# A change to a kernel

A Trainium2 kernel in Tile for eight cores. Each change is traced through the code before it is run; then its result is given, and at the end why.

## The inputs

From the reference program:

~~~python
D_MODEL = 1024
BATCH = 1
SEQ = 1024
DEPTH = 2
GRID_W = 64
CTX_LEN = 256
N_MIXERS = 4
ATT_HEADS = 8
ATT_DK = 64
ATT_DV = 2 * ATT_DK
ATT_QK_WIDTH = ATT_HEADS * 2 * ATT_DK
ATT_WIDTH = ATT_HEADS * ATT_DV
Q_BLOCK = 128
ROPE_BASE = 10000.0
CONF_WIDTH = D_MODEL
CONF_KW = 31
SC_WIDTH = D_MODEL
SC_KW = 3
POOL_WIDTH = D_MODEL
POOL_WINDOWS = (2, 4, 8, 16)
POOL_GROUP = POOL_WIDTH // len(POOL_WINDOWS)
DEEPNORM_ALPHA = (2 * DEPTH) ** 0.25
DEEPNORM_BETA = (8 * DEPTH) ** -0.25
LN_EPS = 1e-5
kernel_name = "hybrid_interleaved_diffusion_block"
_drawn_inputs = setup_float32
def setup_float32(seed: int = 0) -> dict:
    key = jax.random.key(0)
    ks = iter(jax.random.split(key, 64))
    nrm = lambda shape, s: jax.random.normal(next(ks), shape, jnp.float32) * s
    nA, nB, nC, nD = (_layers_of_kind(k) for k in range(N_MIXERS))
    D = D_MODEL
    return {
        "x": nrm((BATCH, SEQ, D), 1.0),
        "c": nrm((BATCH, D), 1.0),
        "ctx": nrm((BATCH, CTX_LEN, D), 1.0),
        "c_ctx": nrm((D,), 1.0),
        "mod_w": nrm((DEPTH, D, 3 * D), D ** -0.5),
        "mod_b": nrm((DEPTH, 3 * D), 0.02),
        "ln_g": 1.0 + nrm((DEPTH, D), 0.05),
        "ln_b": nrm((DEPTH, D), 0.02),
        "attn_w_in": nrm((nA, D, 2 * ATT_QK_WIDTH + 2 * ATT_WIDTH), D ** -0.5),
        "attn_w_out": nrm((nA, ATT_WIDTH, D), ATT_WIDTH ** -0.5 * DEEPNORM_BETA),
        "attn_lambda_q1": nrm((nA, ATT_DK), 0.1),
        "attn_lambda_k1": nrm((nA, ATT_DK), 0.1),
        "attn_lambda_q2": nrm((nA, ATT_DK), 0.1),
        "attn_lambda_k2": nrm((nA, ATT_DK), 0.1),
        "attn_subln_g": 1.0 + nrm((nA, ATT_DV), 0.05),
        "conf_w_in": nrm((nB, D, 3 * CONF_WIDTH), D ** -0.5),
        "conf_dw_w": nrm((nB, CONF_KW, CONF_WIDTH), CONF_KW ** -0.5),
        "conf_dw_b": nrm((nB, CONF_WIDTH), 0.02),
        "conf_ln_g": 1.0 + nrm((nB, CONF_WIDTH), 0.05),
        "conf_ln_b": nrm((nB, CONF_WIDTH), 0.02),
        "conf_w_out": nrm((nB, CONF_WIDTH, D), CONF_WIDTH ** -0.5 * DEEPNORM_BETA),
        "sc_w_in": nrm((nC, D, 4 * SC_WIDTH), D ** -0.5),
        "sc_conv_w": nrm((nC, SC_KW, SC_WIDTH), SC_KW ** -0.5),
        "sc_w_out": nrm((nC, SC_WIDTH, D), SC_WIDTH ** -0.5 * DEEPNORM_BETA),
        "pool_w_in": nrm((nD, D, 2 * POOL_WIDTH), D ** -0.5),
        "pool_w_group": nrm((nD, len(POOL_WINDOWS), POOL_GROUP, POOL_GROUP), POOL_GROUP ** -0.5),
        "pool_scale": 1.0 + nrm((nD, POOL_WIDTH), 0.1),
        "pool_w_out": nrm((nD, POOL_WIDTH, D), POOL_WIDTH ** -0.5 * DEEPNORM_BETA),
    }
def setup_float32(seed=0):
    import zlib
    import numpy as np
    out = dict(_drawn_inputs(seed))
    spreads = {}
    factors = {'mod_b': 5.643,
     'attn_lambda_q1': 200.0,
     'attn_lambda_q2': 45.952,
     'attn_lambda_k2': 23.464,
     'attn_subln_g': 8.0,
     'conf_dw_b': 8.0,
     'conf_ln_g': 8.0,
     'conf_ln_b': 29.984}
    for name, (base, spread) in spreads.items():
        noise = np.random.default_rng([zlib.crc32(name.encode()), seed]).standard_normal(out[name].shape)
        drawn = base * np.exp(spread * noise) if base else spread * noise
        out[name] = __import__('jax').numpy.asarray(drawn.astype(out[name].dtype))
    for name, factor in factors.items():
        out[name] = (out[name] * factor).astype(out[name].dtype)
    return out
def setup_inputs():
    return {k: jnp.asarray(v).astype(jnp.bfloat16) for k, v in setup_float32(0).items()}
~~~

## The kernel

This version passes the check below. Parts that the changes do not touch are left out, as marked.

~~~python
import math
import numpy as np
import ml_dtypes
import concourse.bass as bass
from concourse import mybir
from concourse.masks import make_identity
from concourse.libnrt import logical_to_physical_core_id, get_dma_mask_from_physical
BF = mybir.dt.bfloat16
F32 = mybir.dt.float32
AF = mybir.ActivationFunctionType
OP = mybir.AluOpType
AX = mybir.AxisListType
G = [list(range(8))]
W8 = ("core_a", "core_b", "hbm")
ALPHA = math.sqrt(2.0)
EPS = 1e-5
LR_LO, LR_HI = math.exp(-60.0), math.exp(60.0)
NSUM = 2048
def input_shard_spec():
    return {
        "x": (None, W8, None),
        "ctx": (None, W8, None),
        "c": (None, W8),
        "c_ctx": (W8,),
        "mod_w": (None, W8, None),
        "conf_dw_w": (None, None, W8),
        "conf_dw_b": (None, W8),
    }
def _consts():
# ... lines 30 to 34 left out
    ang = np.concatenate([ar, ar, ac, ac], -1).astype(np.float32)
    cos = np.concatenate([np.cos(ang).T] * 2, 0)
    sin = np.concatenate([np.sin(ang).T] * 2, 0)
    rm = np.zeros((128, 128), np.float32)
# ... lines 39 to 50 left out
    cb = np.concatenate([rm, e4, msk, sel], 1).astype(bf)
    return cb, cos.astype(bf), sin.astype(bf)
def kernel(tc, ins, outs):
    nc = tc.nc
# ... lines 55 to 60 left out
    with tc.sbuf_pool(name="sb", bufs=1) as sb, tc.sbuf_pool(name="wk", bufs=2) as wk, \
            tc.psum_pool(name="ps", bufs=1) as pp, \
            tc.manual_schedule(engines={mybir.EngineType.PE, mybir.EngineType.DVE, mybir.EngineType.Activation}):
        def S(shape, dt, name, tag=None):
            return sb.tile(shape, dt, name=name, tag=tag or name)
        def big():
            return pp.tile([128, 1024], F32, name="big", tag="big", bufs=2)
        def av(name):
            return pp.tile([128, 512], F32, name=name, tag="av", bufs=3)
        pre = [True]
        def misc(shape, dt):
            if pre[0]:
                return pp.tile(shape, dt, name="avm", tag="av", bufs=3)
            return pp.tile(shape, dt, name="misc", tag="misc", bufs=1)
# ... lines 75 to 87 left out
        ld(out=co[:], in_=ins["ctx"][0])
        ld(out=mbr[:], in_=ins["mod_b"].rearrange("l (i p) -> (l i) p", p=128))
        wact = S([1, 1], F32, "wact")
        nc.scalar.activation(wact[:], warm[0:1, 0:1], AF.Tanh)
        ident_t = S([128, 128], BF, "ident")
        make_identity(nc, ident_t[:])
        ident = ident_t[:]
        onesb_t = S([128, 128], BF, "onesb")
        onesf_t = S([128, 128], F32, "onesf")
        nc.gpsimd.memset(onesb_t[:], 1.0)
        nc.gpsimd.memset(onesf_t[:], 1.0)
        onesb, onesf = onesb_t[:], onesf_t[:]
        def fill(n):
            fp_ = pp.tile([128, 512], F32, name="fill", tag="misc", bufs=1)
            for _ in range(n):
                nc.tensor.matmul(fp_[:], lhsT=warm[:, 0:128], rhs=warm[:], start=True, stop=True)
        fill(5)
        def fill_big(n):
            fp_ = big()
            for _ in range(n):
                nc.tensor.matmul(fp_[:, 0:512], lhsT=warm[:, 0:128], rhs=warm[:], start=True, stop=True)
        wi = ins["attn_w_in"][0].rearrange("(k p) n -> p k n", p=128)
        wvz = S([128, 8, 256], BF, "wvz")
        wa = [S([128, 8, 128], BF, f"wa{j}") for j in range(2)]
        ld(out=wa[0][:], in_=wi[:, :, bass.ds(pid * 128, 128)])
        rm = cb[:, 0:128]
        e4 = cb[:, 128:160]
        msk = cb[0:32, 160:164]
        sel = cb[0:32, 164:172]
        mm = nc.tensor.matmul
        negh = S([128, 1], F32, "negh")
        nc.gpsimd.memset(negh[:], -0.5)
        inv = S([128, 1], BF, "inv")
        nc.gpsimd.memset(inv[:], 1.0 / 1024)
        def tr(o, i, idn):
            mm(o, lhsT=i, rhs=idn, start=True, stop=True, is_transpose=True)
        xT = S([128, 8, 128], BF, "xT")
        cxT = S([128, 8, 32], BF, "cxT")
        def xtr(j):
            tps = pp.tile([128, 2, 128], BF, name="tps", tag="av", bufs=3)
            for i in range(2):
                k = 2 * j + i
                tr(tps[:, i, :], xo[:, 128 * k:128 * k + 128], ident)
            nc.vector.tensor_copy(xT[:, 2 * j:2 * j + 2, :], tps[:])
        xtr(0)
        cth = S([128, 2], F32, "cth")
        nc.scalar.activation(cth[:], ccol[:], AF.Tanh, scale=0.5)
        chf = S([128, 2], F32, "chf")
        csl = S([128, 2], BF, "csl")
        nc.vector.tensor_scalar_mul(chf[:], ccol[:], 0.5)
        nc.vector.scalar_tensor_tensor(csl[:], cth[:], 1.0, chf[:], op0=OP.add, op1=OP.mult)
        xal = S([128, 4, 8, 2, 128], BF, "xal", "xal")
        xall = [xal[:, j] for j in range(4)]
        cal = S([128, 8, 8, 32], BF, "cal")
        def modpart(n, mw, mps, w):
            for i in range(n):
                last = mm(mps[:, i * w:i * w + w], lhsT=mw[:, 128 * i:128 * i + 128], rhs=csl[:, 0:w], start=(i == 0), stop=True,
                          skip_group_check=True)
            return last
        xtr(1)
        xtr(2)
        xtr(3)
        fill(1)
        mps0 = misc([128, 32], F32)
        colev = modpart(16, mw0, mps0, 2)
        col0 = S([128, 32], F32, "mcol0")
        nc.vector.tensor_copy(col0[:], mps0[:])
        cps_ = pp.tile([128, 8, 32], BF, name="ctps", tag="av", bufs=3)
        for k in range(8):
            tr(cps_[:, k, :], co[:, 128 * k:128 * k + 128], ident[0:32, 0:32])
        nc.vector.tensor_copy(cxT[:], cps_[:])
        mbp = misc([128, 48], BF)
        tr(mbp[:], mbr[:], ident[0:48, 0:48])
        mbc = S([128, 48], F32, "mbc")
        nc.vector.tensor_copy(mbc[:], mbp[:])
        for l in range(2):
            nc.vector.tensor_scalar_add(mbc[:, 24 * l + 8:24 * l + 16], mbc[:, 24 * l + 8:24 * l + 16], 1.0)
        fill(4)
        mcp0 = S([128, 8, 32], F32, "mcp0")
        with tc.collective(replica_groups=G, shared_outs=[xal[:], cal[:], mcp0[:]], sems=6) as cc:
            def agx(j):
                return cc.remote_dma_broadcast_einops(xall[j], xT[:, 2 * j:2 * j + 2, :], remote_sem=cc.sems[j],
                                                      repeat="R p k f -> S p R k f")
            n0 = agx(0)
            nr = cc.remote_dma_broadcast_einops(mcp0[:], col0[:], remote_sem=cc.sems[4], repeat="R p f -> S p R f")
            n1, n2, n3 = agx(1), agx(2), agx(3)
            n4 = cc.remote_dma_broadcast_einops(cal[:], cxT[:], remote_sem=cc.sems[5], repeat="R p k f -> S p R k f")
            cc.wait_inc(cc.sems[0], n0, acquire=[xall[0]])
            fence0 = cc.wait_inc(cc.sems[4], nr, acquire=[mcp0[:]])
            cc.wait_inc(cc.sems[1], n1, acquire=[xall[1]])
            cc.wait_inc(cc.sems[2], n2, acquire=[xall[2]])
            cc.wait_inc(cc.sems[3], n3, acquire=[xall[3]])
            fence1 = cc.wait_inc(cc.sems[5], n4, acquire=[cal[:]])
        def after(inst, fence):
            tc.add_manual_dep(inst.ins, fence.ins.name, mybir.DependencyInfo(mybir.DependencyClass.Sync, mybir.DependencyReason.DATA))
        def ldl(fence, **kw):
            after(nc.sync.dma_start(**kw), fence)
        ldl(colev, out=wa[1][:], in_=wi[:, :, bass.ds(pid * 128 + 1024, 128)])
        cos = S([128, 1024], BF, "cos")
        sin = S([128, 1024], BF, "sin")
        mwg = S([128, 1024], BF, "mwg", "mw")
        lq = S([64, 4], BF, "lq")
        sg = S([128, 1], BF, "sg")
        ldl(fence0, out=cb[:], in_=d_cb[:])
        ldl(fence0, out=cos[:], in_=d_cos[:])
        ldl(fence0, out=sin[:], in_=d_sin[:])
        ldl(fence0, out=wvz[:, :, 0:128], in_=wi[:, :, bass.ds(pid * 128 + 2048, 128)])
        ldl(fence0, out=mwg[:], in_=ins["mod_w"][0, :, 2048:3072])
        ldl(fence0, out=wvz[:, :, 128:256], in_=wi[:, :, bass.ds(pid * 128 + 3072, 128)])
        for j, n in enumerate(["attn_lambda_q1", "attn_lambda_k1", "attn_lambda_q2", "attn_lambda_k2"]):
            ldl(fence0, out=lq[:, j:j + 1], in_=ins[n].rearrange("o p -> p o"))
        ldl(fence0, out=sg[:], in_=ins["attn_subln_g"].rearrange("o p -> p o"))
        W = {}
        wc = []
        rowb = []
        def modsum(dst, src, bias):
            nc.vector.tensor_reduce(dst, src, axis=AX.X, op=OP.add)
            nc.vector.tensor_add(dst, dst, bias)
        def misc1(shape, dt):
            return pp.tile(shape, dt, name="misc", tag="misc", bufs=1)
        def gate_diag(l, g):
            gc = S([128, 8], F32, f"gatec{l}")
            nc.vector.tensor_scalar_mul(gc[:], g, 1.0 / ALPHA)
            gd = S([128, 8, 128], BF, f"gated{l}", "gated")
            for k in range(8):
                nc.vector.tensor_scalar_mul(gd[:, k, :], ident, gc[:, k:k + 1])
            W["gd", l] = gd
            W["gr", l] = S([128, 1024], BF, f"gater{l}", "gater")
        def gate_mm(l, h):
            ps = misc1([128, 512], F32)
            mm(ps[:], lhsT=onesb, rhs=W["gd", l][:, 4 * h:4 * h + 4, :].rearrange("p a b -> p (a b)"), start=True, stop=True)
            W["gps", l, h] = ps
        def gate_ev(l, h):
            nc.vector.tensor_copy(W["gr", l][:, 512 * h:512 * h + 512], W["gps", l, h][:])
        mc0 = S([128, 16, 2], F32, "mc0")
        modsum(mc0[:], mcp0[:].rearrange("p r (i w) -> p i w r", w=2), mbc[:, 0:16].unsqueeze(2).to_broadcast([128, 16, 2]))
        hx = [S([128, 1024], BF, f"hx{k}") for k in range(8)]
        hc = [S([128, 256], BF, f"hc{k}") for k in range(8)]
        qT = S([128, 1024], BF, "qT")
        kT = S([128, 1280], BF, "kT")
        qk0 = [big(), big()]
        qk1 = [av("qps1"), av("kps1")]
        def mod_x(k):
            xa = xall[k // 2]
            nc.vector.tensor_scalar(hx[k][:].rearrange("p (r f) -> p r f", r=8), xa[:, :, k % 2, 0:128],
                                    mc0[:, 8 + k, 0:1], mc0[:, k, 0:1], op0=OP.mult, op1=OP.add)
        def mod_c(k):
            nc.scalar.activation(hc[k][:].rearrange("p (r f) -> p r f", r=8), cal[:, :, k, :], AF.Identity,
                                 scale=mc0[:, 8 + k, 1:2], bias=mc0[:, k, 1:2])
        def proj(dst, w, h, kk):
            for k in kk:
                mm(dst[:, 0:512], lhsT=wa[w][:, k, :], rhs=hx[k][:, 512 * h:512 * h + 512], start=(k == 0), stop=(k == 7))
        qb = {}
        def evac(which, h):
            t = wk.tile([128, 512], BF, name="qb", bufs=4)
            src = (qk0, qk1)[h][which]
            nc.scalar.copy(t[:], src[:, 0:512])
            t1 = wk.tile([128, 512], BF, name="t1", bufs=4)
            (nc.vector if h == 0 else nc.gpsimd).tensor_tensor(out=t1[:], in0=t[:], in1=cos[:, 512 * h:512 * h + 512], op=OP.mult)
            qb[which, h] = t, t1
        def rope_mm(which, h, ps):
            mm(ps, lhsT=rm, rhs=qb[which, h][0][:], start=True, stop=True)
            qb[which, h] += (ps, wk.tile([128, 512], BF, name="t2"))
        def rope_sin(which, h):
            _, t1, ps, t2 = qb[which, h]
            nc.vector.tensor_mul(t2[:], ps, sin[:, 512 * h:512 * h + 512])
        def rope_add(which, h):
            _, t1, ps, t2 = qb[which, h]
            nc.vector.tensor_add((qT, kT)[which][:, 512 * h:512 * h + 512], t1[:], t2[:])
        for j in range(3):
            for k in (2 * j, 2 * j + 1):
                mod_x(k)
            for k in (2 * j, 2 * j + 1):
                proj(qk0[0], 0, 0, (k,))
                proj(qk1[0], 0, 1, (k,))
            for k in (2 * j, 2 * j + 1):
                proj(qk0[1], 1, 0, (k,))
                proj(qk1[1], 1, 1, (k,))
        for k in (6, 7):
            mod_x(k)
        for k in range(8):
            mod_c(k)
        kk = (6, 7)
        proj(qk0[0], 0, 0, kk)
        proj(qk0[1], 1, 0, kk)
        evac(0, 0)
        evac(1, 0)
        proj(qk1[1], 1, 1, kk)
        rope_mm(0, 0, qk0[0][:, 512:1024])
        proj(qk1[0], 0, 1, kk)
        evac(1, 1)
        evac(0, 1)
        rope_mm(1, 0, qk0[1][:, 512:1024])
        rope_sin(0, 0)
        rope_sin(1, 0)
        rope_add(0, 0)
        rope_add(1, 0)
        vts = [S([128, 129], BF, f"vt{t}") for t in range(10)]
        for t in range(10):
            nc.gpsimd.memset(vts[t][:, 128:129], 1.0)
        gz = S([128, 8, 128], F32, "gz")
        def pv(t, ps=None):
            ps = ps or misc1([128, 128], F32)[:]
            for k in range(8):
                mm(ps, lhsT=hx[k][:, 128 * t:128 * t + 128], rhs=wvz[:, k, 0:128], start=(k == 0), stop=(k == 7))
            nc.vector.tensor_copy(vts[t][:, 0:128], ps)
        def pz_mm(t, ps):
            for i in range(2):
                for k in range(8):
                    mm(ps[:, i, :], lhsT=hx[k][:, 128 * (t + i):128 * (t + i) + 128], rhs=wvz[:, k, 128:256],
                       start=(k == 0), stop=(k == 7))
        def pz_th(ps):
            th = wk.tile([128, 2, 128], F32, name="thz", bufs=2)
            nc.scalar.activation(th[:], ps, AF.Tanh, scale=0.5)
            return th
        def pz_gz(t, ps, th):
            nc.vector.scalar_tensor_tensor(gz[:, t:t + 2, :], th[:], 1.0, ps, op0=OP.add, op1=OP.mult)
        def pz(t):
            ps = misc1([128, 2, 128], F32)
            pz_mm(t, ps)
            pz_gz(t, ps[:], pz_th(ps[:]))
        def vctx():
            ps = misc1([128, 256], F32)
            for i in range(2):
                for k in range(8):
                    mm(ps[:, 128 * i:128 * i + 128], lhsT=hc[k][:, 128 * i:128 * i + 128], rhs=wvz[:, k, 0:128],
                       start=(k == 0), stop=(k == 7))
            for i in range(2):
                nc.vector.tensor_copy(vts[8 + i][:, 0:128], ps[:, 128 * i:128 * i + 128])
        def rsqrt_(dst, var, eps):
            n = dst.shape[1]
            ve = wk.tile([128, 4], F32, name="ve")
            nc.vector.tensor_scalar_add(ve[:, 0:n], var, eps)
            nc.gpsimd.tensor_tensor(out=dst, in0=ve[:, 0:n], in1=negh[:].to_broadcast([128, n]), op=OP.pow)
        def fold_sg():
            sgc = S([128, 1], F32, "sgc")
            nc.vector.tensor_scalar_mul(sgc[:], sg[:], 0.4)
            nc.vector.tensor_scalar_mul(W["gr", 0][:], W["gr", 0][:], sgc[:])
        def prep_lambda():
            lpf = S([64, 2], F32, "lpf")
            nc.vector.tensor_mul(lpf[:, 0:1], lq[:, 0:1], lq[:, 1:2])
            nc.vector.tensor_mul(lpf[:, 1:2], lq[:, 2:3], lq[:, 3:4])
            lps = misc1([128, 2], F32)
            mm(lps[:], lhsT=onesf[0:64, :], rhs=lpf[:], start=True, stop=True)
            le = S([128, 2], F32, "le")
            lsb = S([128, 2], F32, "lsb")
            nc.vector.tensor_copy(lsb[:], lps[:])
            nc.scalar.activation(le[:], lsb[:], AF.Exp)
            nlam = S([128, 1], F32, "nlam")
            nc.vector.scalar_tensor_tensor(nlam[:], le[:, 1:2], -0.2, le[:, 0:1], op0=OP.add, op1=OP.subtract)
            W["nlam"] = nlam
        def prep_vec():
            vps = misc1([128, 33], BF)
            tr(vps[:], vrow[:], ident[0:33, 0:33])
            vcol = S([128, 33], F32, "vcol")
            nc.vector.tensor_copy(vcol[:], vps[:])
            W["vcol"] = vcol
        def prep_mod1():
            mc1 = S([128, 24], F32, "mc1")
            modsum(mc1[:], mcp1[:].rearrange("p r i -> p i r"), mbc[:, 24:48])
            vcol = W["vcol"]
            acol = S([128, 8], F32, "acol")
            bcol = S([128, 8], F32, "bcol")
            nc.vector.tensor_mul(acol[:], vcol[:, 16:24], mc1[:, 8:16])
            nc.vector.tensor_mul(bcol[:], vcol[:, 24:32], mc1[:, 8:16])
            nc.vector.tensor_add(bcol[:], bcol[:], mc1[:, 0:8])
            W["acol"], W["bcol"] = acol, bcol
            gate_diag(1, mc1[:, 16:24])
        def prep_conv():
            wrep = S([32, 4, 4, 32], BF, "wrep")
            nc.vector.tensor_tensor(out=wrep[:], in0=wcr[:].rearrange("p (g c) -> p g c", g=4).unsqueeze(2).to_broadcast([32, 4, 4, 32]),
                                    in1=msk.unsqueeze(1).unsqueeze(3).to_broadcast([32, 4, 4, 32]), op=OP.mult)
            W["wrep"] = wrep
        def prep_conv2():
            wrep = W["wrep"]
            wps = misc1([128, 32], F32)
            for g in range(4):
                mm(wps[:, 8 * g:8 * g + 8], lhsT=wrep[:, g].rearrange("p s c -> p (s c)"), rhs=sel, start=True, stop=True)
            wcol = S([128, 32], BF, "wcol")
            nc.vector.tensor_copy(wcol[:], wps[:])
            w4 = S([128, 32, 32], BF, "w4")
            nc.gpsimd.tensor_tensor(out=w4[:], in0=wcol[:].unsqueeze(2).to_broadcast([128, 32, 32]),
                                    in1=e4.unsqueeze(1).to_broadcast([128, 32, 32]), op=OP.mult)
            W["w4"] = w4
        def gfold(l, key, ks):
            def f():
                w = wo if l == 0 else W["wco"]
                for k in ks:
                    nc.vector.tensor_mul(w[:, k, :], w[:, k, :], W["gr", l][:])
            return f
        kcps = misc1([128, 256], F32)
        for k in range(8):
            mm(kcps[:], lhsT=wa[1][:, k, :], rhs=hc[k][:], start=(k == 0), stop=(k == 7))
        nc.scalar.copy(kT[:, 1024:1280], kcps[:])
        gmp = misc1([128, 8], F32)
# ... lines 383 to 411 left out
        def gate0_sum():
            g0 = S([128, 8], F32, "g0")
            modsum(g0[:], gcp[:].rearrange("p r i -> p i r"), mbc[:, 16:24])
            gate_diag(0, g0[:])
        rope_mm(1, 1, av("rk1")[:])
        rope_mm(0, 1, av("rq1")[:])
        rope_sin(1, 1)
        rope_sin(0, 1)
        pv(0)
        pre[0] = False
# ... lines 422 to 427 left out
        def score(s):
            qh, kt = s // 10, s % 10
            sp = big()
            ks = slice(128 * kt, 128 * kt + 128)
            for m in range(2):
                hp = slice(64 * m, 64 * m + 64)
                mm(sp[:, 512 * m:512 * m + 512], lhsT=kT[hp, ks], rhs=qT[hp, 512 * qh:512 * qh + 512], start=True, stop=True)
            p = wk.tile([128, 1024], BF, name="pexp", bufs=4)
            nc.scalar.activation(p[:], sp[:], AF.Exp, scale=0.125)
            pts[s] = p
        def slot(b, i):
            q, m = i // 2, i % 2
            bank, c = (m, q) if q < 3 else (2, m)
            return b[bank][:, 129 * c:129 * c + 129]
        def attend(s):
            qh, kt = s // 10, s % 10
            if kt == 0:
                accs[qh] = [av(f"acc{b}") for b in range(3)]
            p = pts[s]
            for i in range(8):
                c0 = 512 * (i % 2) + 128 * (i // 2)
                mm(slot(accs[qh], i), lhsT=p[:, c0:c0 + 128], rhs=vts[kt][:], start=(kt == 0 and i in (0, 1, 6)),
                   stop=(kt == 9), skip_group_check=True)
        def NB(b):
            return 3 if b < 2 else 2
        def view(acc, b):
            return acc[b][:, 0:129 * NB(b)].rearrange("p (a c) -> p a c", c=129)
        def rows(qh):
            lr = lrs[:, 8 * qh:8 * qh + 8]
            lr2 = lr.rearrange("p (m q) -> p m q", m=2)
            for b, dst in enumerate((lr[:, 0:3], lr[:, 4:7], lr2[:, :, 3])):
                nc.vector.reciprocal(dst, view(accs[qh], b)[:, :, 128])
            lm = S([128, 4], F32, f"lm{qh}")
            nc.vector.tensor_scalar_mul(lm[:], lr[:, 4:8], W["nlam"][:])
            return lr, lm
        def diag_dg(qh):
            W["dg"] = wk.tile([128, 4, 128], BF, name="dg", bufs=1)
            for i in range(4):
                nc.vector.tensor_scalar_mul(W["dg"][:, i, :], ident, rs[:, 4 * qh + i:4 * qh + i + 1])
        def diag_t(qh, ptiles, copies):
            for i in range(4):
                t = ptiles[i // 2]
                mm(t[:, 128 * (i % 2):128 * (i % 2) + 128], lhsT=og[:, 4 * qh + i, :], rhs=W["dg"][:, i, :], start=True, stop=True)
            for j in range(2):
                copies[j](yT[:, 4 * qh + 2 * j:4 * qh + 2 * j + 2, :].rearrange("p a b -> p (a b)"), ptiles[j])
        def load_silu():
            t = wk.tile([1, 1], F32, name="wact2")
            nc.scalar.activation(t[:], warm[0:1, 0:1], AF.Silu)
        def combine(qh):
            lr, lm = rows(qh)
            if qh == 1:
                W["pz", 4] = misc1([128, 2, 128], F32)
                W["pz", 6] = zt[0][:, 512:768].rearrange("p (a b) -> p a b", a=2)
                pz_mm(4, W["pz", 4])
                inr = S([128, 16], F32, "inr")
                nc.vector.tensor_scalar(inr[:], lrs[:], LR_HI, None, op0=OP.is_lt)
                cnt = S([128, 1], F32, "cnt")
                nc.vector.scalar_tensor_tensor(inr[:], lrs[:], LR_LO, inr[:], op0=OP.is_gt, op1=OP.mult, accum_out=cnt[:])
                W["gps"] = zt[0][0:1, 0:1]
                mm(W["gps"], lhsT=cnt[:], rhs=onesf[:, 0:1], start=True, stop=True)
                pz_mm(6, W["pz", 6])
            W["o", qh] = S([128, 4, 128], F32, f"o{qh}")
            for i in range(4):
                t0 = wk.tile([128, 128], F32, name="t0", bufs=4)
                nc.scalar.activation(t0[:], slot(accs[qh], 2 * i)[:, 0:128], AF.Copy, scale=lr[:, i:i + 1])
                nc.vector.scalar_tensor_tensor(W["o", qh][:, i, :], slot(accs[qh], 2 * i + 1)[:, 0:128], lm[:, i:i + 1], t0[:],
                                               op0=OP.mult, op1=OP.add)
        def sumsq(qh, i, act=False):
            if i == 0:
                W["ss", qh] = S([128, 4], F32, f"ss{qh}")
            o = W["o", qh][:, i, :]
            jk = wk.tile([128, 128], F32, name="jk")
            if act:
                nc.scalar.activation(jk[:], o, AF.Square, scale=1.0 / math.sqrt(512.0), accum_out=W["ss", qh][:, i:i + 1])
            else:
                nc.vector.scalar_tensor_tensor(jk[:], o, 1.0 / (512 if qh else 128), o, op0=OP.mult, op1=OP.mult,
                                               accum_out=W["ss", qh][:, i:i + 1])
        def gated(qh, i, e):
            e.tensor_tensor(out=og[:, 4 * qh + i, :], in0=W["o", qh][:, i, :], in1=gz[:, 4 * qh + i, :], op=OP.mult)
        def post0b():
            for i in range(4):
                sumsq(0, i)
            rsqrt_(rs[:, 0:4], W["ss", 0][:], EPS)
            for i in range(4):
                gated(0, i, nc.gpsimd)
        def post0c():
            pt = misc1([128, 512], F32)
            diag_t(0, (pt[:, 0:256], pt[:, 256:512]), (nc.vector.tensor_copy, nc.vector.tensor_copy))
        def safe_attention():
            qz = S([128, 2, 128], BF, "qz", "jk0")
            nc.vector.memset(qz[:], 0.0)
            with tc.For_i(0, 8) as qt:
                for m in range(2):
                    hp = slice(64 * m, 64 * m + 64)
                    nc.vector.tensor_copy(qz[hp, m, :], qT[hp, bass.ds(qt * 128, 128)])
                ls = wk.tile([128, 4], F32, name="ls")
                mx = wk.tile([128, 4], F32, name="mxs")
                acc = av("sacc")
                for m in range(2):
                    sa, sc = big(), big()
                    q = qz[:, m, :]
                    mm(sa[:, 0:512], lhsT=q, rhs=kT[:, 0:512], start=True, stop=True)
                    mm(sa[:, 512:1024], lhsT=q, rhs=kT[:, 512:1024], start=True, stop=True)
                    mm(sc[:, 0:256], lhsT=q, rhs=kT[:, 1024:1280], start=True, stop=True)
                    nc.vector.tensor_reduce(mx[:, 0:1], sa[:], axis=AX.X, op=OP.max)
                    nc.vector.tensor_reduce(mx[:, 1:2], sc[:, 0:256], axis=AX.X, op=OP.max)
                    nc.vector.tensor_tensor(out=mx[:, 2:3], in0=mx[:, 0:1], in1=mx[:, 1:2], op=OP.max)
                    nc.vector.tensor_scalar_mul(mx[:, 3:4], mx[:, 2:3], -0.125)
                    pa = wk.tile([128, 1024], BF, name="pa", tag="pexp", bufs=4)
                    pb = wk.tile([128, 1024], BF, name="pb", tag="pexp", bufs=4)
                    nc.scalar.activation(pa[:], sa[:], AF.Exp, scale=0.125, bias=mx[:, 3:4])
                    nc.scalar.activation(pb[:, 0:256], sc[:, 0:256], AF.Exp, scale=0.125, bias=mx[:, 3:4])
                    for k2 in range(5):
                        tpp = misc([128, 2, 128], BF)
                        for i in range(2):
                            kt = 2 * k2 + i
                            tr(tpp[:, i, :], pa[:, 128 * kt:128 * kt + 128] if kt < 8 else pb[:, 128 * (kt - 8):128 * (kt - 8) + 128], ident)
                        pT = wk.tile([128, 2, 128], BF, name="pT", tag="t1", bufs=4)
                        nc.vector.tensor_copy(pT[:], tpp[:])
                        for i in range(2):
                            mm(acc[:, 256 * m:256 * m + 129], lhsT=pT[:, i, :], rhs=vts[2 * k2 + i][:],
                               start=(k2 == 0 and i == 0), stop=(k2 == 4 and i == 1))
                    nc.vector.reciprocal(ls[:, m:m + 1], acc[:, 256 * m + 128:256 * m + 129])
                nc.vector.tensor_mul(ls[:, 2:3], ls[:, 1:2], W["nlam"][:])
                t0 = wk.tile([128, 128], F32, name="st0", tag="t0", bufs=4)
                nc.vector.tensor_scalar_mul(t0[:], acc[:, 0:128], ls[:, 0:1])
                oo = wk.tile([128, 128], F32, name="so", tag="t0", bufs=4)
                nc.vector.scalar_tensor_tensor(oo[:], acc[:, 256:384], ls[:, 2:3], t0[:], op0=OP.mult, op1=OP.add)
                jk = wk.tile([128, 128], F32, name="sjk", tag="jk")
                nc.vector.scalar_tensor_tensor(jk[:], oo[:], 1.0 / 128, oo[:], op0=OP.mult, op1=OP.mult, accum_out=ls[:, 3:4])
                rr = wk.tile([128, 4], F32, name="srs")
                rsqrt_(rr[:, 0:1], ls[:, 3:4], EPS)
                nc.vector.scalar_tensor_tensor(og[:, bass.ds(qt, 1), :].rearrange("p a b -> p (a b)"), oo[:], rr[:, 0:1],
                                               gz[:, bass.ds(qt, 1), :].rearrange("p a b -> p (a b)"), op0=OP.mult, op1=OP.mult)
            nc.vector.memset(rs[:], 2.0)
            tp = misc([128, 4, 128], BF)
            for i in range(4):
                tr(tp[:, i, :], og[:, i, :], ident)
            nc.vector.tensor_copy(yT[:, 0:4, :], tp[:])
        hooks = {s: [lambda s=s: pv(s + 3)] for s in range(5)}
        hooks[0] += [lambda: rope_add(1, 1), lambda: rope_add(0, 1)]
        hooks[3] += [gate0_sum]
        hooks[8] = [fold_sg]
        hooks[5] = [vctx]
        hooks[4] = [lambda: gate_ev(0, 0)] + hooks[4]
        hooks[7] = [lambda: gate_ev(0, 1), prep_conv]
        hooks[9] = [gfold(0, 0, (0,))]
        hooks[10] = [gfold(0, 0, (1,)), gfold(0, 0, (2,))]
        hooks[11] = [gfold(0, 0, (3,))]
        hooks[12] = [post0b, gfold(0, 0, (4,))]
        hooks[13] = [gfold(0, 0, (5,))]
        hooks[14] = [gfold(0, 0, (6,))]
        hooks[15] = [lambda: diag_dg(0), gfold(0, 0, (7,))]
        hooks[17] = [post0c]
        before = {6: lambda: pz(0), 8: lambda: pz(2)}
        after_ = {3: lambda: gate_mm(0, 0), 4: prep_lambda, 6: lambda: gate_mm(0, 1), 9: lambda: combine(0), 11: prep_conv2, 13: prep_vec, 16: load_silu}
        score(0)
        score(1)
        pv(1, av("pv1")[:, 0:128])
        pv(2)
        for s in range(20):
            if s in before:
                before[s]()
            if s < 18 and s % 2 == 0:
                score(s + 2)
                score(s + 3)
            for f in hooks.get(s, ()):
                f()
            attend(s)
            if s in after_:
                after_[s]()
        zt = [big(), big()]
        combine(1)
        sumsq(1, 0, True)
        sumsq(1, 1, True)
        nc.scalar.activation(gz[:, 4:6, :], W["pz", 4][:], AF.Silu)
        flag = S([1, 1], mybir.dt.int32, "flag")
        nc.scalar.copy(flag[:], W["gps"])
        sumsq(1, 2)
        sumsq(1, 3)
        nc.scalar.activation(gz[:, 6:8, :], W["pz", 6], AF.Silu)
        rsqrt_(rs[:, 4:8], W["ss", 1][:], EPS / 4)
        for i in range(4):
            gated(1, i, nc.vector)
        modpart(24, mw1, zt[1][:, 0:24], 1)
        col1 = S([128, 24], F32, "mcol1")
        nc.scalar.copy(col1[:], zt[1][:, 0:24])
        mcp1 = S([128, 8, 24], F32, "mcp1")
        fv = nc.values_load(flag[0:1, 0:1], min_val=0, max_val=NSUM)
        with tc.If(fv < NSUM):
            safe_attention()
        pt1 = [big(), big()]
        diag_dg(1)
        diag_t(1, [t[:, 0:256] for t in pt1], (nc.vector.tensor_copy, nc.vector.tensor_copy))
        load_silu()
        yA = S([128, 8, 128], BF, "yA", "xT")
        with tc.collective(replica_groups=G, shared_outs=[yA[:], mcp1[:]], sems=2) as cc:
            n1 = cc.remote_dma_broadcast_einops(mcp1[:], col1[:], remote_sem=cc.sems[1], repeat="R p f -> S p R f")
            n = cc.remote_dma_broadcast_einops(yA[:], yT[:], remote_sem=cc.sems[0], rearrange="R p S f -> S p R f")
            cc.wait_inc(cc.sems[1], n1, acquire=[mcp1[:]])
            fence3 = cc.wait_inc(cc.sems[0], n, acquire=[yA[:]])
        u4 = S([128, 4, 1056], BF, "u4", "mw")
        vcol, w4 = W["vcol"], W["w4"]
        g0r, b0r = rowb
        wco = S([128, 8, 1024], BF, "wco", "xal")
        ldl(fence3, out=wco[:], in_=ins["conf_w_out"][0].rearrange("(k p) n -> p k n", p=128))
        W["wco"] = wco
        g1r = S([128, 1024], BF, "ln_g1", "cos")
        b1r = S([128, 1024], BF, "ln_b1", "sin")
        ldl(fence3, out=g1r[:], in_=ins["ln_g"][1].partition_broadcast(128))
        ldl(fence3, out=b1r[:], in_=ins["ln_b"][1].partition_broadcast(128))
        GR = ((0, 512), (512, 384), (896, 128))
        xps = [av(f"xp{g}") for g in range(3)]
        for ps, (c0, n) in zip(xps, GR):
            mm(ps[:, 0:n], lhsT=ident, rhs=xo[:, c0:c0 + n], start=True, stop=False)
        fill(4)
        prep_mod1()
        acol, bcol = W["acol"], W["bcol"]
        nc.vector.memset(u4[:, :, 0:16], 0.0)
        nc.vector.memset(u4[:, :, 1036:1056], 0.0)
        st0 = S([128, 3, 6], F32, "st0")
        for g, (ps, (c0, n)) in enumerate(zip(xps, GR)):
            for k in range(8):
                mm(ps[:, 0:n], lhsT=yA[:, k, :], rhs=wo[:, k, c0:c0 + n], start=False, stop=(k == 7))
            nc.vector.bn_stats(st0[:, g, :], ps[:, 0:n])
        tps2 = [big(), big()]
        W["gps1"] = tps2[1][:, 0:512], tps2[1][:, 512:1024]
        for h in range(2):
            mm(W["gps1"][h], lhsT=onesb, rhs=W["gd", 1][:, 4 * h:4 * h + 4, :].rearrange("p a b -> p (a b)"),
               start=True, stop=True)
        fill(4)
        mv0 = S([128, 2], F32, "mv0")
        nc.vector.bn_aggr(mv0[:], st0[:])
# ... lines 661 to 664 left out
        xc = [S([128, 512], BF, f"xc{h}", f"wa{h}") for h in range(2)]
        nc.scalar.activation(xc[0][:], xps[0][:], AF.Identity, bias=nmu0[:])
        nc.vector.tensor_scalar(xc[1][:, 0:384], xps[1][:, 0:384], mv0[:, 0:1], None, op0=OP.subtract)
        nc.scalar.activation(xc[1][:, 384:512], xps[2][:, 0:128], AF.Identity, bias=nmu0[:])
        dg0 = S([128, 128], BF, "dg0")
        nc.vector.tensor_scalar_mul(dg0[:], ident, rst0[:])
# ... lines 671 to 677 left out
        for k in range(8):
            if (k // 2) % 2:
                nc.scalar.activation(h1[k][:], tb[k], AF.Identity, scale=acol[:, k:k + 1], bias=bcol[:, k:k + 1])
            else:
                nc.vector.tensor_scalar(h1[k][:], tb[k], acol[:, k:k + 1], bcol[:, k:k + 1], op0=OP.mult, op1=OP.add)
        for h in range(2):
            nc.vector.tensor_copy(W["gr", 1][:, 512 * h:512 * h + 512], W["gps1"][h])
        gfold(1, 1, range(4))()
        x1 = S([128, 1024], BF, "x1", "hx1")
        for h in range(2):
            nc.scalar.activation(x1[:, 512 * h:512 * h + 512], xc[h][:], AF.Copy, scale=rst0[:])
        nc.gpsimd.tensor_tensor(out=x1[:], in0=x1[:], in1=g0r[:], op=OP.mult)
        nc.gpsimd.tensor_tensor(out=x1[:], in0=x1[:], in1=b0r[:], op=OP.add)
        uT = S([128, 8, 128], BF, "uT", "hx2")
        for j in range(2):
# ... lines 693 to 700 left out
            th = wk.tile([128, 512], F32, name="thg", tag="th")
            nc.scalar.activation(th[:], gg[:], AF.Tanh, scale=0.5)
            for e in range(2):
                nc.vector.scalar_tensor_tensor(uT[:, 4 * j + 2 * e:4 * j + 2 * e + 2, :].rearrange("p a b -> p (a b)"),
                                               th[:, 256 * e:256 * e + 256], 1.0, gas[e][:, 0:256], op0=OP.add, op1=OP.mult)
            if j == 0:
                gfold(1, 1, range(4, 8))()
        with tc.collective(replica_groups=G, shared_outs=[u4[:]], sems=1) as cc:
            n = 0
# ... lines 710 to 725 left out
        def stats(hs):
            for k in range(hs.start, hs.stop):
                for a, src in enumerate((cv, sq)):
                    mm(stp[:, k, a:a + 1], lhsT=src[:, k, :], rhs=inv[:], start=(k == 0 and a == 0), stop=True,
                       skip_group_check=True)
        prev = None
        for t0_, n in ((0, 512), (512, 384), (896, 128)):
# ... lines 733 to 739 left out
            hs = slice(t0_ // 128, (t0_ + n) // 128)
            nc.scalar.activation(cv[:, hs, :].rearrange("p a b -> p (a b)"), cps[:, 0:n], AF.Identity, bias=vcol[:, 32:33])
            nc.vector.tensor_mul(sq[:, hs, :], cv[:, hs, :], cv[:, hs, :])
            prev = hs
# ... lines 744 to 756 left out
        me = S([128, 2], F32, "me")
        nc.vector.tensor_reduce(me[:], sta[:].rearrange("p r a -> p a r"), axis=AX.X, op=OP.add)
        meb = S([128, 1], BF, "meb")
        nc.scalar.copy(meb[:], me[:, 0:1])
        nm2 = S([128, 1], F32, "nm2")
        nc.vector.scalar_tensor_tensor(nm2[:], me[:, 0:1], -1.0, me[:, 0:1], op0=OP.mult, op1=OP.mult)
        va = S([128, 1], F32, "va")
        nc.vector.scalar_tensor_tensor(va[:], me[:, 1:2], EPS, nm2[:], op0=OP.add, op1=OP.add)
        rst = S([128, 1], BF, "rst")
        nc.gpsimd.tensor_tensor(out=rst[:], in0=va[:], in1=negh[:], op=OP.pow)
        bps = [misc1([128, 128], F32), big()]
        bst = [S([128, 128], BF, f"bst{a}") for a in range(2)]
# ... lines 769 to 774 left out
        for ps, (c0, n) in zip(fps, GR):
# ... lines 776 to 778 left out
        def sub_(a, b):
            nc.vector.tensor_sub(n1[:, a:b, :], ct[:, a:b, :], bc[0].to_broadcast([128, b - a, 128]))
        def mul_(a, b):
            nc.vector.tensor_mul(n1[:, a:b, :], n1[:, a:b, :], bc[1].to_broadcast([128, b - a, 128]))
            for k in range(a, b):
                nc.scalar.activation(thv[:, k, :], n1[:, k, :], AF.Silu, scale=vcol[:, k:k + 1], bias=vcol[:, 8 + k:9 + k])
        def gate_(a, b):
            nc.vector.tensor_mul(y2[:, a:b, :], thv[:, a:b, :], zs[:, a:b, :])
# ... lines 787 to 789 left out
        nc.scalar.copy(bst[1][:], bps[1][:, 0:128])
        fill(4)
        mul_(0, 1)
        mul_(1, 2)
# ... lines 794 to 801 left out
        gate_(6, 8)
        for kk in ((0,), (1,), (2, 3), (4, 5, 6, 7)):
            for ps, (c0, n) in zip(fps, GR):
                for k in kk:
                    mm(ps[:, 0:n], lhsT=y2[:, k, :], rhs=wco[:, k, c0:c0 + n], start=False, stop=(k == 7))
        st1 = S([128, 3, 6], F32, "st1")
        for g, (ps, (c0, n)) in enumerate(zip(fps, GR)):
# ... lines 809 to 817 left out
        xh = S([128, 512], BF, "xh", "hx3")
        nc.vector.scalar_tensor_tensor(tf[:], fps[0][:], mv1[:, 0:1], g1r[:, 0:512], op0=OP.subtract, op1=OP.mult)
        nc.scalar.activation(xh[:, 0:384], fps[1][:, 0:384], AF.Identity, bias=nmu1[:])
        nc.scalar.activation(xh[:, 384:512], fps[2][:, 0:128], AF.Identity, bias=nmu1[:])
        for q in range(2):
            cs = slice(256 * q, 256 * q + 256)
            nc.scalar.activation(xh[:, cs], xh[:, cs], AF.Copy, scale=rst1[:])
            nc.vector.scalar_tensor_tensor(xf[:, cs], tf[:, cs], rst1[:], b1r[:, cs], op0=OP.mult, op1=OP.add)
        for q in range(2):
            cs = slice(256 * q, 256 * q + 256)
# ... lines 828 to 830 left out
        NP = 4
        CW = 1024 // NP
        with tc.collective(replica_groups=G, shared_outs=[wo[:]], sems=NP) as cc:
            for arm in tc.SwitchCoreId([mybir.EngineType.Pool], n=128):
# ... lines 835 to 838 left out
                if me_ == 0:
# ... lines 840 to 842 left out
                    for i in range(NP):
                        cc.wait_inc(cc.sems[i], tot, acquire=[wo[:, :, CW * i:CW * i + CW]])
                else:
                    for i in range(NP):
                        cs = slice(CW * i, CW * i + CW)
# ... lines 848 to 855 left out
~~~

## The check

Each version is built for the chip and then run in the instruction-level simulator with its race detector on. The run must end, and the outputs must be finite and agree with the reference within bounds. A version can fail by a data race, a semaphore race, a deadlock, NaN or inf, wrong values, a read of memory that it has not written, or a refusal by the build. The simulator fills memory that was never written with NaN and refuses most reads of bytes that still belong to an earlier tile. Tile gives a tile its slot at its first write; tiles of one tag take their slots in the order in which the code first writes them, while other ready work may be reordered; a deadlock over slots is found when the kernel is built.

## Change 1, to the kernel above

~~~diff
--- before.py
+++ after.py
@@ -162,7 +162,7 @@
         nc.vector.tensor_copy(mbc[:], mbp[:])
         for l in range(2):
             nc.vector.tensor_scalar_add(mbc[:, 24 * l + 8:24 * l + 16], mbc[:, 24 * l + 8:24 * l + 16], 1.0)
-        fill(4)
+        fill(7)
         mcp0 = S([128, 8, 32], F32, "mcp0")
         with tc.collective(replica_groups=G, shared_outs=[xal[:], cal[:], mcp0[:]], sems=6) as cc:
             def agx(j):
@@ -232,8 +232,8 @@
             nc.vector.tensor_scalar(hx[k][:].rearrange("p (r f) -> p r f", r=8), xa[:, :, k % 2, 0:128],
                                     mc0[:, 8 + k, 0:1], mc0[:, k, 0:1], op0=OP.mult, op1=OP.add)
         def mod_c(k):
-            nc.scalar.activation(hc[k][:].rearrange("p (r f) -> p r f", r=8), cal[:, :, k, :], AF.Identity,
-                                 scale=mc0[:, 8 + k, 1:2], bias=mc0[:, k, 1:2])
+            nc.vector.tensor_scalar(hc[k][:].rearrange("p (r f) -> p r f", r=8), cal[:, :, k, :],
+                                    mc0[:, 8 + k, 1:2], mc0[:, k, 1:2], op0=OP.mult, op1=OP.add)
         def proj(dst, w, h, kk):
             for k in kk:
                 mm(dst[:, 0:512], lhsT=wa[w][:, k, :], rhs=hx[k][:, 512 * h:512 * h + 512], start=(k == 0), stop=(k == 7))
@@ -243,7 +243,7 @@
             src = (qk0, qk1)[h][which]
             nc.scalar.copy(t[:], src[:, 0:512])
             t1 = wk.tile([128, 512], BF, name="t1", bufs=4)
-            (nc.vector if h == 0 else nc.gpsimd).tensor_tensor(out=t1[:], in0=t[:], in1=cos[:, 512 * h:512 * h + 512], op=OP.mult)
+            nc.vector.tensor_tensor(out=t1[:], in0=t[:], in1=cos[:, 512 * h:512 * h + 512], op=OP.mult)
             qb[which, h] = t, t1
         def rope_mm(which, h, ps):
             mm(ps, lhsT=rm, rhs=qb[which, h][0][:], start=True, stop=True)
@@ -254,31 +254,22 @@
         def rope_add(which, h):
             _, t1, ps, t2 = qb[which, h]
             nc.vector.tensor_add((qT, kT)[which][:, 512 * h:512 * h + 512], t1[:], t2[:])
-        for j in range(3):
-            for k in (2 * j, 2 * j + 1):
-                mod_x(k)
-            for k in (2 * j, 2 * j + 1):
-                proj(qk0[0], 0, 0, (k,))
-                proj(qk1[0], 0, 1, (k,))
-            for k in (2 * j, 2 * j + 1):
-                proj(qk0[1], 1, 0, (k,))
-                proj(qk1[1], 1, 1, (k,))
-        for k in (6, 7):
+        for k in range(8):
             mod_x(k)
+            proj(qk0[0], 0, 0, (k,))
+            proj(qk1[0], 0, 1, (k,))
+        evac(0, 0)
+        evac(0, 1)
+        proj(qk0[1], 1, 0, range(4))
+        rope_mm(0, 0, qk0[0][:, 512:1024])
+        rope_sin(0, 0)
+        proj(qk0[1], 1, 0, range(4, 8))
         for k in range(8):
             mod_c(k)
-        kk = (6, 7)
-        proj(qk0[0], 0, 0, kk)
-        proj(qk0[1], 1, 0, kk)
-        evac(0, 0)
         evac(1, 0)
-        proj(qk1[1], 1, 1, kk)
-        rope_mm(0, 0, qk0[0][:, 512:1024])
-        proj(qk1[0], 0, 1, kk)
+        proj(qk1[1], 1, 1, range(8))
         evac(1, 1)
-        evac(0, 1)
         rope_mm(1, 0, qk0[1][:, 512:1024])
-        rope_sin(0, 0)
         rope_sin(1, 0)
         rope_add(0, 0)
         rope_add(1, 0)
@@ -567,20 +558,20 @@
         hooks = {s: [lambda s=s: pv(s + 3)] for s in range(5)}
         hooks[0] += [lambda: rope_add(1, 1), lambda: rope_add(0, 1)]
         hooks[3] += [gate0_sum]
-        hooks[8] = [fold_sg]
         hooks[5] = [vctx]
-        hooks[4] = [lambda: gate_ev(0, 0)] + hooks[4]
-        hooks[7] = [lambda: gate_ev(0, 1), prep_conv]
-        hooks[9] = [gfold(0, 0, (0,))]
-        hooks[10] = [gfold(0, 0, (1,)), gfold(0, 0, (2,))]
-        hooks[11] = [gfold(0, 0, (3,))]
-        hooks[12] = [post0b, gfold(0, 0, (4,))]
-        hooks[13] = [gfold(0, 0, (5,))]
-        hooks[14] = [gfold(0, 0, (6,))]
-        hooks[15] = [lambda: diag_dg(0), gfold(0, 0, (7,))]
+        hooks[7] = [lambda: gate_ev(0, 0)]
+        hooks[9] = [lambda: gate_ev(0, 1), prep_conv]
+        hooks[10] = [fold_sg, gfold(0, 0, (0,))]
+        hooks[11] = [gfold(0, 0, (1,))]
+        hooks[12] = [post0b, gfold(0, 0, (2,))]
+        hooks[13] = [gfold(0, 0, (3,))]
+        hooks[14] = [gfold(0, 0, (4,))]
+        hooks[15] = [lambda: diag_dg(0), gfold(0, 0, (5,))]
+        hooks[16] = [gfold(0, 0, (6,))]
         hooks[17] = [post0c]
+        hooks[18] = [gfold(0, 0, (7,))]
         before = {6: lambda: pz(0), 8: lambda: pz(2)}
-        after_ = {3: lambda: gate_mm(0, 0), 4: prep_lambda, 6: lambda: gate_mm(0, 1), 9: lambda: combine(0), 11: prep_conv2, 13: prep_vec, 16: load_silu}
+        after_ = {4: prep_lambda, 6: lambda: gate_mm(0, 0), 8: lambda: gate_mm(0, 1), 9: lambda: combine(0), 11: prep_conv2, 13: prep_vec, 16: load_silu}
         score(0)
         score(1)
         pv(1, av("pv1")[:, 0:128])
~~~

### Trace

**Step 1. The hunks, in order.**
- `fill(4)` becomes `fill(7)`: three more matmuls into a "misc" tile, one bank.
- `mod_c`: ACT Identity becomes a DVE `tensor_scalar`; reads `cal` and `mc0[..., 1:2]`, writes `hc[k]`.
- `evac`: the h=1 cosine product moves from Pool to DVE; touches "qb", "t1" and `cos`.
- The projection block is reordered: `qk0` (tag "big", 2 slots of two banks), `qk1` (tag "av", 3 slots), "t2" (2 slots).
- Hook tables: `gate_mm`, `gate_ev`, `prep_conv`, `fold_sg` and `gfold` move to later trips; "misc" (1 slot), `W["gr", 0]` and `wo` are touched.

**Step 2. The fill.** `fp_` is [128, 512] F32, 2048 bytes, one bank. Each of the 7 matmuls has `start=True` and reads only `warm`, which `fill(5)` already read. No other engine reads the result, and the slot is free once the seventh matmul finishes. The next "misc" tile is `kcps`, later on PE. Nothing else changes here.

**Step 3. `mod_c` on DVE.** Is the operand set legal? The output view is [128, 8, 32] of `hc[k]`, and `cal[:, :, k, :]` is [128, 8, 32]. Both are bf16 in SBUF, and the two scalars are [128, 1] fp32 columns. The Trainium skill (scalar operands of VectorE) requires two pointer scalars of one instruction to share a dtype, and both come from `mc0`. There is one tensor input, starting at partition 0. The arithmetic `in*scale + bias` is what the old Identity computed. `mc0` is written by `modsum` earlier on DVE, and `cal` arrives under `cc.wait_inc(cc.sems[5], n4, acquire=[cal[:]])`. The remote sends need `xT`, `col0` and `cxT`, all copied before this block, so a DVE wait for `cal` cannot hold up its own arrival. The reader `kcps` comes later and depends on the `hc` tiles through Tile.

**Step 4. The `evac` product.** Both inputs are bf16 SBUF tiles of 128 partitions, starting in the same quadrant: `t[:]` and `cos[:, 512:1024]`. `cos` is loaded by `ldl(fence0, ...)`, which waits for the `sems[4]` fence, never for DVE work that follows. The read therefore gets its data.

**Step 5. Accumulation in the new projection order.** `proj` sets `start=(k == 0), stop=(k == 7)`.
- Loop, k=0: `mod_x(0)`, then `qk0[0]` and `qk1[0]` start. k=4: both add. k=7: both stop. All eight `hx` exist after it.
- `qk0[1]`: `range(4)` gives k=0 with start, then 1 to 3; `range(4, 8)` gives 4 to 7 with stop.
- `qk1[1]`: `range(8)`, complete.

Every group sees each k once. Between the halves of `qk0[1]` sits `rope_mm(0, 0, qk0[0][:, 512:1024])`, with `start=True`. Could it clear the open group's bits? The Trainium skill (PSUM) says such a matmul clears the 2 KiB bank holding its output. Columns 512 to 1023 are the second bank of `qk0[0]`; the open group lies in the first bank of `qk0[1]`, another slot. The partial sum survives.

**Step 6. Waits across the engines in this block.** PE, DVE and ACT keep program order.
- ACT: copy(0,0), copy(0,1), copy(1,0), copy(1,1), then the `kT` context copy.
- DVE: `mod_x` 0 to 7, t1(0,0), t1(0,1), `rope_sin(0,0)`, `mod_c` 0 to 7, t1(1,0), t1(1,1), `rope_sin(1,0)`, two adds.
- PE: loop, four matmuls of `qk0[1]`, `rope_mm(0,0)`, four more, eight of `qk1[1]`, `rope_mm(1,0)`.

`rope_mm(0,0)` needs ACT's first copy, which needs only the loop. `rope_sin(0,0)` needs that matmul, which needs nothing from `mod_c`. Copy(1,0) needs the second half of `qk0[1]`, whose inputs are complete. Each wait points backward in the listing, so no cycle appears.

**Step 7. Slots of this block.** "big": `qk0[0]` then `qk0[1]`, first written in that order. "av": `qps1`, then `kps1`, then `rk1`; `rq1` takes the slot of `qps1`, free after copy(0,1). "qb" and "t1" have four tiles for four slots. "t2": written for (0,0), (1,0), (1,1), (0,1). The third needs `rope_add(0,0)`, the fourth `rope_add(1,0)`; both precede `rope_sin(1, 1)` on DVE. `score(0)` gets a "big" slot after `rope_sin(0,0)`, already issued. The allocations in the omitted lines 383 to 411 cannot be counted, but the diff leaves them alone.

**Step 8. The single "misc" slot in the attention loop.**
- s=4: `pv(7)`, then `prep_lambda`, each evacuated on DVE within itself.
- s=5: `vctx`. s=6: `pz(0)`, then after `attend(6)`, `gate_mm(0, 0)`.
- s=7: the first hook, `gate_ev(0, 0)`, empties it. No other "misc" write lies between.
- s=8: `pz(2)`, then `gate_mm(0, 1)`. s=9: `gate_ev(0, 1)` first.
- s=11: `prep_conv2`; s=13: `prep_vec`; s=17: `post0c`.

Could `pz(2)` at s=8 wait on a tile whose reader is later? Its predecessor's reader ran at s=7, so it could not. `gate_mm` needs `W["gd", 0]`, made by `gate0_sum` at s=3.

**Step 9. The gate fold.** `fold_sg` multiplies all 1024 columns of `W["gr", 0]`; its halves are written at s=7 and s=9, and it now runs at s=10. Is every k folded once? s=10: 0; 11: 1; 12: 2; 13: 3; 14: 4; 15: 5; 16: 6; 18: 7. All eight, each after `fold_sg`. The output matmuls reading `wo[:, k, ...]` come after the collective that fills `yA`. The "gater" slot passes to layer 1 only when `W["gr", 1]` is written, after the last fold.

**Step 10. Moved conv preparation.** `prep_conv` writes `wrep` at s=9; `prep_conv2` reads it after s=11. `hooks[4]` still holds `pv(7)` from the comprehension, so `vts[7]` is written before `attend(7)`.

**Step 11. Forecast.** No fault emerged. The riskiest access is `rope_mm(0, 0, ...)` inside the open `qk0[1]` group, closed by its target `qk0[0][:, 512:1024]`; next is the single "misc" slot, closed by `hooks[7] = [lambda: gate_ev(0, 0)]`. The version should pass.

Verdict before the run: it passes the check (chance of passing: 90 in 100).

### Result

The version passed the check.

## Why change 1 passed

A near version deadlocked:

~~~text
concourse.bass_interp.DeadlockException: Deadlock detected!
Tile misc_664 (needed by I-665, InstMatmult from kernel.py::288) is waiting for a slot of tag 'misc' (without tag= or offset=, a tile's tag is its name) of pool 'ps' (bufs=1); all of that tag's slots are held by misc_662.
If the tiles on a line above must be live at the same time, raise bufs= for their tag or give some of them another tag.
Core 0, ins I-666, InstMatmult from kernel.py::288 deadlocked waiting for instruction I-665, InstMatmult from kernel.py::288 to start in instruction I-666
[cut]
~~~

From that version to this one:

~~~diff
--- before.py
+++ after.py
@@ -559,18 +559,18 @@
         hooks[0] += [lambda: rope_add(1, 1), lambda: rope_add(0, 1)]
         hooks[3] += [gate0_sum]
-        hooks[8] = [fold_sg]
         hooks[5] = [vctx]
-        hooks[6] = [lambda: gate_ev(0, 0)]
-        hooks[7] = [lambda: gate_ev(0, 1), prep_conv]
-        hooks[9] = [gfold(0, 0, (0,))]
-        hooks[10] = [gfold(0, 0, (1,)), gfold(0, 0, (2,))]
-        hooks[11] = [gfold(0, 0, (3,))]
-        hooks[12] = [post0b, gfold(0, 0, (4,))]
-        hooks[13] = [gfold(0, 0, (5,))]
-        hooks[14] = [gfold(0, 0, (6,))]
-        hooks[15] = [lambda: diag_dg(0), gfold(0, 0, (7,))]
+        hooks[7] = [lambda: gate_ev(0, 0)]
+        hooks[9] = [lambda: gate_ev(0, 1), prep_conv]
+        hooks[10] = [fold_sg, gfold(0, 0, (0,))]
+        hooks[11] = [gfold(0, 0, (1,))]
+        hooks[12] = [post0b, gfold(0, 0, (2,))]
+        hooks[13] = [gfold(0, 0, (3,))]
+        hooks[14] = [gfold(0, 0, (4,))]
+        hooks[15] = [lambda: diag_dg(0), gfold(0, 0, (5,))]
+        hooks[16] = [gfold(0, 0, (6,))]
         hooks[17] = [post0c]
+        hooks[18] = [gfold(0, 0, (7,))]
         before = {6: lambda: pz(0), 8: lambda: pz(2)}
-        after_ = {4: prep_lambda, 5: lambda: gate_mm(0, 0), 6: lambda: gate_mm(0, 1), 9: lambda: combine(0), 11: prep_conv2, 13: prep_vec, 16: load_silu}
+        after_ = {4: prep_lambda, 6: lambda: gate_mm(0, 0), 8: lambda: gate_mm(0, 1), 9: lambda: combine(0), 11: prep_conv2, 13: prep_vec, 16: load_silu}
         score(0)
         score(1)
~~~

The risk lies in the one `misc` slot (`bufs=1`) inside the attention loop. Each trip runs `before[s]`, then on even trips below 18 the next two scores, then `hooks[s]`, then `attend(s)`, then `after_[s]`. A gate product left in `misc` by `after_` must therefore be copied out by a hook before any later `before` or hook writes a new `misc` tile.

Here `gate_mm(0, 0)` follows `attend(6)`; trip 7 has no `before`, and `hooks[7] = [lambda: gate_ev(0, 0)]` empties the slot. `gate_mm(0, 1)` follows `attend(8)`, after `pz(2)`; `hooks[9]` begins with its copy.

The near version put `gate_mm(0, 0)` after trip 5 and `gate_ev(0, 0)` in `hooks[6]`. But `before[6]`, `pz(0)`, runs ahead of that hook. Its matmul needs the slot; the copy that frees it stands on DVE behind `pz_gz`, which reads that matmul's result. The message says `misc_664`, needed by I-665, waits while `misc_662` holds the slot. I-665 is a matmul from line 288: counted back from the mark for lines 383 to 411, the `mm` of `pz_mm` is line 297 of the first kernel, and the shorter projection block moves it up nine lines, to 288. So `misc_664` is the `pz(0)` tile, and `misc_662` is the `misc` tile written just before it, that of `gate_mm(0, 0)`.

The deciding rule comes from the code's manual order and single slot, and the message confirms it. Older placement was safe too: its copy came first in `hooks[4]`.

On a chip. No chip run of this version is shown, and a pass in the simulator leaves that open.

The trace in hindsight. Step 8 decided it: listing the `misc` tiles trip by trip, with `pz(0)` ahead of `gate_mm(0, 0)` at s=6 and the copy first at s=7, is the ordering that the near version broke. The pass settles, in the simulator, the doubts about the reordered projection groups in step 5, the engine waits in step 6 and the slots in step 7. Step 7 leaves the allocations in the left-out lines uncounted and says so. The trace put the question to `pz(2)`; for `pz(0)` it gave only the order.

To carry over. When an evacuation from a single-slot PSUM tag moves between per-trip `before`, hook and `after_` tables, list that tag's writes and reads in the order the loop runs them, and check that no new tile is written on an in-order engine before the old tile's last reader is issued.
